# A change to a kernel

A Trainium2 kernel in raw Bass. Each change is traced through the code before it is run; then its result is given, and at the end why.

## The inputs

From the reference program:

~~~python
D_MODEL = 1024
BATCH = 1
SEQ = 256
DEPTH = 4
N_MIXERS = 3
HEAD_DIM = 64
RMS_EPS = 1e-6
NSA_HEADS = 16
NSA_GROUPS = 4
NSA_REP = NSA_HEADS // NSA_GROUPS
NSA_KV = NSA_GROUPS * HEAD_DIM
CMP_BLOCK = 32
CMP_STRIDE = 16
CMP_HIDDEN = 256
SLC_BLOCK = 64
SLC_TOPK = 16
WINDOW = 512
WIN_QBLOCK = 128
NSA_Q_CHUNK = 64
NSA_IN = NSA_HEADS * HEAD_DIM + 6 * NSA_KV + 3 * NSA_HEADS
NSA_SPLITS = [NSA_HEADS * HEAD_DIM + i * NSA_KV for i in range(7)]
MOBA_HEADS = 16
MOBA_BLOCK = 256
MOBA_TOPK = 3
MOBA_Q_CHUNK = 32
CONV_WIDTH = 3
D_FF = -(-8 * D_MODEL // (3 * 256)) * 256
DEPTH_2 = 2
GRID_W = 64
CTX_LEN = 256
Q_BLOCK = 128
ROPE_THETA = 10000.0
LN_EPS = 1e-5
D_FF_2 = 4 * D_MODEL
MLA_HEADS = 8
MLA_Q_RANK = 512
MLA_KV_RANK = 256
MLA_NOPE = 128
MLA_ROPE = 64
MLA_V = 128
NA_HEADS = 16
NA_HEAD_DIM = D_MODEL // NA_HEADS
NA_WIN_ROWS = 8
NA_WIN_COLS = 16
GQA_HEAD_DIM = 128
GQA_Q_HEADS = D_MODEL // GQA_HEAD_DIM
GQA_KV_HEADS = GQA_Q_HEADS // 4
def setup_inputs(seed=0):
    out = dict(first_inputs(seed))
    for name, value in second_inputs(seed + 1).items():
        if name != "x":
            out[name + "_2"] = value
    return out
def setup_inputs(seed=0):
    import zlib
    import numpy as np
    out = dict(_drawn_inputs(seed))
    spreads = {}
    factors = {'norm_final': 3.011,
     'nsa_cmp_pos_k': 6.396,
     'mla_q_norm_2': 8.0,
     'mla_kv_norm_2': 8.0,
     'na_b_qkv_2': 8.0,
     'na_rpb_2': 8.0}
    for name, (base, spread) in spreads.items():
        noise = np.random.default_rng([zlib.crc32(name.encode()), seed]).standard_normal(out[name].shape)
        drawn = base * np.exp(spread * noise) if base else spread * noise
        out[name] = __import__('jax').numpy.asarray(drawn.astype(out[name].dtype))
    for name, factor in factors.items():
        out[name] = (out[name] * factor).astype(out[name].dtype)
    return out
~~~

## The kernel

This version passes the check below. Parts that the changes do not touch are left out, as marked.

~~~python
from contextlib import ExitStack
import concourse.bass as bass
from concourse import mybir
from concourse.alu_op_type import AluOpType as ALU
import numpy as np
ACT = mybir.ActivationFunctionType
F32 = mybir.dt.float32
F32R = mybir.dt.float32r
AX_X = mybir.AxisListType.X
P = 128
D = 1024
S = 256
KD = D // P
# ... lines 14 to 32 left out
LAT = slice(S, 2 * S)
# ... lines 34 to 78 left out
GATE_UNITS = [n for n, (stage, j) in enumerate((stage, j) for stage, _ in PROGRAM for j in range(len(WIDTHS[stage])))
              if stage == "nsa" and j == 13]
HALF_FREED = [n for n, (stage, j) in enumerate((stage, j) for stage, _ in PROGRAM for j in range(len(WIDTHS[stage])))
# ... lines 82 to 84 left out
SMALL = {}
_at = 0
for _name, _width in [
    ("norm_mix", 4 * KD), ("rms_eps", 1), ("ident", P), ("ones", P), ("norm_ffn", 4 * KD), ("norm_final", KD), ("ada_b", MOD_TILES),
    ("ln1_g", 2 * KD), ("ln1_b", 2 * KD), ("ln2_g", 2 * KD), ("ln2_b", 2 * KD), ("q_norm", QR), ("kv_norm", KR),
    ("na_bq", KD), ("na_bk", KD), ("conv_w", 3 * KD), ("pos", 2 * 2 * CMP_BLOCK // 2), ("ln_eps", 1),
    ("zero", 1), ("valid", 2), ("cmp_mask", 2 * CS), ("causal", 2 * P),
    ("cos", S), ("sin", S),
]:
# ... lines 94 to 100 stand in the diff
    return "AD"[j % 2] if quarter < 3 else None
FIRST_SMALL = slice(0, SMALL["ones"].stop)
REST_SMALL = slice(SMALL["ones"].stop, N_SMALL)
class Counts:
    def __init__(self):
        self.n = {"unit": 0, "ada": 0, "A": 0, "D": 0, "E": 0, "mid": 0, "hid": 0, "relu": 0, "res": 0}
    def next(self, name):
        self.n[name] += 1
        return self.n[name] - 1
# ... lines 110 to 115 left out
def program(nc, weights, small, x_t, c_rows, ctx_t, na_bias, na_bv, out_t):
    with ExitStack() as ctx:
        def sem(name):
            return ctx.enter_context(nc.semaphore(name))
        def sb(name, shape, dt=F32):
            return ctx.enter_context(nc.sbuf_tensor(name, shape, dt))
# ... lines 122 to 125 left out
        X = sb("X", [P, KD, 2 * S])
# ... lines 127 to 157 left out
        r_row = sb("r_row", [P, S])
# ... lines 159 to 171 left out
        ps = ctx.enter_context(nc.psum_tensor("ps", [P, 8, 512], F32))
# ... lines 173 to 182 left out
        MEAN, TOK, SPREAD = 4, 5, 6
# ... lines 184 to 187 left out
        warm = sem("warm")
        small_loaded, rest_loaded, x_loaded = sem("small_loaded"), sem("rest_loaded"), [sem("x_loaded0"), sem("x_loaded1")]
        landed = [[sem(f"landed{i}_{h}") for h in range(2)] for i in range(SLOTS)]
        hi_split, lo_split = sem("hi_split"), sem("lo_split")
        unit_done, quarter_high = sem("unit_done"), sem("quarter_high")
        half_free = sem("half_free")
        mid_ready = sem("mid_ready")
        taken = {r: sem(f"taken_{r}") for r in "ADE"}
        c_loaded, c_late_loaded, ada_landed = sem("c_loaded"), sem("c_late_loaded"), [sem("ada_landed0"), sem("ada_landed1")]
        ada_sum, c_late_ready = sem("ada_sum"), sem("c_late_ready")
        res_sq, res_acc, sum_done = sem("res_sq"), sem("res_acc"), sem("sum_done")
        std_ready = sem("std_ready")
        ln = {e: sem(f"ln_{e}") for e in ("pair", "shift", "squared", "added", "summed", "mean", "totals", "var", "std",
                                          "recip", "spread")}
        recip_ready, spread_done = sem("recip_ready"), sem("spread_done")
        centered, x_norm = sem("centered"), sem("x_norm")
        normed, norm_hi, operand = sem("normed"), sem("norm_hi"), sem("operand")
        hid_f, hid_h, hid_ready = sem("hid_f"), sem("hid_h"), sem("hid_ready")
        low_copied, gate_scaled, silu_done = sem("low_copied"), sem("gate_scaled"), sem("silu_done")
        dve_step, act_step = sem("dve_step"), sem("act_step")
        att = {n: {e: sem(f"{n}_{e}") for e in ("s_ready", "s_taken", "exp_done", "p_ready", "t_ready",
                                                "t_taken", "pv_done", "o_hi", "o_ready")}
               for n in ("nsa0", "nsa1", "moba0", "mla0", "na0")}
        nsa_once = {e: sem(e) for e in ("gelu_t", "gates_t", "gates", "cmp_scores", "cmp_added", "cmp_shifted", "cmp_exp", "cmp_p", "cmp_t",
                                     "blocks_hi", "blocks_ready", "gelu_raw", "gelu", "gelu_ready")}
        nsa = [{e: sem(f"{e}{j}") for e in ("shifted", "blocks", "cmp_t_taken")} | nsa_once
               for j in range(2)]
        conv_hi, conv_ready = sem("conv_hi"), sem("conv_ready")
        ctx_loaded, rope_ready, mods_ready = sem("ctx_loaded"), sem("rope_ready"), sem("mods_ready")
        low = {e: sem(f"low_{e}") for e in ("squared", "totals", "std", "recip", "spread")}
        low_high = {e: sem(f"low_high_{e}") for e in ("q", "k", "pe")}
        low_split = {e: sem(f"low_split_{e}") for e in ("q", "k", "pe")}
        na_high = {e: sem(f"na_high_{e}") for e in "qk"}
# ... lines 221 to 226 stand in the diff
            if n > 0:
                eng.wait_ge(s, n)
        def raw(u, c):
            return w_raw[:, u % SLOTS, c]
        gate_at = 2 * GROUPS * CS * 2 + 2 * 2 * GROUPS * P
        gate_both = hid_lo[:, gate_at:gate_at + KD * 6 * HEADS].rearrange("p (k x c) -> p k x c", x=2, c=3 * HEADS)
        def split_parts(u, j):
            c = halves(UNIT_WIDTHS[u])[j]
            if u in GATE_UNITS and j == 1:
                return gate_both[:, :, 0, :], gate_both[:, :, 1, :], raw(u, c).rearrange("p (k c) -> p k c", c=3 * HEADS)
            return w_hi[:, u % SLOTS, c], w_lo[:, u % SLOTS, c], raw(u, c)
        def unit(cnt, rings, banks=None):
            u, made = cnt.next("unit"), []
            for j, ring in enumerate(rings):
# ... lines 241 to 255 left out
        def tail(cnt):
            units, made = [cnt.next("unit") for _ in range(2)], []
            for c in (CTX, LAT):
                for i, ring in enumerate("DA"):
# ... lines 260 to 373 left out
        c_act = [X[:, KD // 2 * j:KD // 2 * (j + 1), CTX] for j in range(2)]
# ... lines 375 to 382 left out
        LOW_RANK = (QR, KR)
# ... lines 384 to 387 left out
        mean_row = p_ring[:, 2, LAT]
# ... lines 389 to 401 left out
        block = ctx.enter_context(nc.Block())
        @block.sync
        def _(sp):
            def load(at):
                kind, n = STREAM[at]
                width = STREAM_WIDTHS[at]
                src = weights[:, at * UC:at * UC + width]
                if kind == "ada":
                    wait(sp, ada_sum, 4 + 2 * (n - 1))
                    if n == ADA_EARLY:
                        sp.wait_ge(att["mla0"]["o_ready"], MLA_H)
                    if n == MOD_LAST:
                        sp.wait_ge(att["na0"]["s_taken"], len(ITEMS["na0"]))
                    sp.dma_start(ada_w[:, n % 2, 0:width], src).then_inc(ada_landed[n % 2], 16)
                else:
                    for h, c in enumerate(halves(width)):
                        if h == 0 and n - SLOTS in HALF_FREED:
                            sp.wait_ge(half_free, HALF_FREED.index(n - SLOTS) + 1)
                        else:
                            wait(sp, unit_done, n - SLOTS + 1)
                        sp.dma_start(raw(n, c), src[:, c]).then_inc(landed[n % SLOTS][h], 16)
            load(0)
            x_rows = x_t.rearrange("(k p) t -> p k t", p=P)
            for h in range(2):
                tiles = slice(KD // 2 * h, KD // 2 * (h + 1))
                sp.dma_start(X[:, tiles, LAT], x_rows[:, tiles]).then_inc(x_loaded[h], 16)
            for at in range(1, len(STREAM)):
                load(at)
            out = out_t.rearrange("(k p) t -> p k t", p=P)
            for h in range(4):
                tiles = slice(2 * h, 2 * h + 2)
                sp.wait_ge(x_final, min(tiles.stop, END_SHARED))
                wait(sp, x_shared, tiles.stop - END_SHARED)
                sp.dma_start(out[:, tiles, :], X[:, tiles, LAT]).then_inc(stored, 16)
            sp.wait_ge(stored, 64)
        @block.tensor
        def _(pe):
            cnt = Counts()
            n = dict(tile=0, hid=0, ln=0, chain=0, squares=0, res=0, recip=0, unit=None, fresh=None)
# ... lines 441 to 454 left out
            def wide_lows(out, slot, tile, xs, stop=False):
                for k, x in enumerate(xs):
# ... lines 457 to 460 left out
            def wide_highs(out, slot, tile, xs, start, stop):
                for k, x in enumerate(xs):
# ... lines 463 to 471 left out
            def fm(out, slot, tile, xs, start=True, stop=True, tile_at=None):
                for k, x in enumerate(xs):
# ... lines 474 to 477 left out
            def tm(out, slot, cols, xs):
                for k, (xh, xl) in enumerate(xs):
# ... lines 480 to 491 left out
            def fm_unit(rings, xs, tile_at=None, each=False, between=None):
# ... lines 493 to 495 left out
                if (each or n["fresh"] is not None) and len(rings) == 2:
                    for j in range(2):
                        start_product(rings[j], made[j][1])
                    for k, x in enumerate(xs):
                        tile_at(k)
                        for j, (bank, p, (ready, _)) in enumerate(made):
# ... lines 502 to 507 left out
                for j, (bank, p, (ready, _)) in enumerate(made):
# ... lines 509 to 565 left out
            def out_units(src, tile_ready, between=None, begun=0, many=4, first="D"):
                for i in range(begun, many):
                    fm_unit(2 * ("D" if i else first), src, None if i else lambda k: pe.wait_ge(tile_ready, k + 1), i == 0,
                            between if i == 1 else None)
# ... lines 570 to 572 left out
            def layer_mean(c, bank):
                pe.wait_ge(ln["summed"], n["chain"])
                mm(ps[:, bank, 0:c.stop - c.start], ones, ln_sum[:, c], True, True).then_inc(ln["mean"], 1)
            def layer_totals(c, tok_bank, many):
                pe.wait_ge(ln["summed"], n["chain"])
# ... lines 578 to 587 left out
            def layer_spread(first, many, bank, at):
                pe.wait_ge(ln["recip"], n["chain"])
# ... lines 590 to 592 left out
                last.then_inc(ln["spread"], 1)
            def layer_sums(T):
                n["ln"] += 1
                n["chain"] += 1
                layer_totals(slice(0, T), TOK, KD)
                layer_mean(slice(0, T), MEAN)
                layer_spread(0, T // P, SPREAD, 0)
            def stream_mean(s_):
                n["chain"] += 1
# ... lines 602 to 617 left out
                        last = fm_tile(ps[:, q["bank"], 0:S], q["u"] % SLOTS, q["m"] * KD + k, xs[k], k == 0, k == KD - 1)
# ... lines 619 to 765 left out
            def run_nsa(j):
# ... lines 767 to 867 left out
                def value_piece(tt, piece, between=None):
# ... lines 869 to 875 left out
                    for k in range(many * piece, many * (piece + 1)):
# ... lines 877 to 879 left out
                        for t, (x, w) in enumerate([(xh, w_hi), (xl, w_hi), (xh, w_lo)]):
# ... lines 881 to 917 left out
            def run_moba(_):
# ... lines 919 to 934 left out
                def value_part(u, h, tt, p):
                    begin(u)
                    bank, many = BANK["A"] + p % 2, KD // 2
                    for k, (xh, xl) in enumerate(raw_tokens(tt)[many * h:many * (h + 1)]):
# ... lines 939 to 951 left out
                def lower_values():
                    u, made = unit(cnt, "AA")
                    for tt, (_, p, (ready, _)) in enumerate(made):
# ... lines 955 to 985 left out
                def out(tiles):
                    for k in tiles:
                        pe.wait_ge(m["o_ready"], k + 1)
                        for j, (bank, _, (ready, _)) in enumerate(out_made):
# ... lines 990 to 1009 left out
            def gate_up(j, xs):
                u, made = unit(cnt, "AD", pair_banks(j))
                begin(u)
                if j == 0:
                    for k, x in enumerate(xs):
                        operand_at(k)
                        for m, (bank, _, _) in enumerate(made if k < KD - 1 else ()):
# ... lines 1017 to 1019 left out
                    for m, (bank, p, (ready, _)) in enumerate(made):
# ... lines 1021 to 1025 left out
                for m, (bank, _, _) in enumerate(made):
                    wide_highs(ps[:, bank, :], u % SLOTS, m * KD, xs, True, False)
                for m, (bank, _, (ready, _)) in enumerate(made):
# ... lines 1029 to 1069 left out
            def by_stream(rings, hooks):
                units = [unit(cnt, r) for r in rings]
                for c in (CTX, LAT):
# ... lines 1073 to 1075 left out
                    for i, (u, made) in enumerate(units):
# ... lines 1077 to 1097 left out
            def low_spread(i):
# ... lines 1099 to 1101 left out
                last.then_inc(low["spread"], 1)
# ... lines 1103 to 1137 left out
            def run_mlp(i):
# ... lines 1139 to 1144 left out
                def plain_up():
# ... lines 1146 to 1149 left out
                    def arrives(k):
# ... lines 1151 to 1153 left out
                        if k == 5:
                            stay_busy(2)
                            n["ln"] += 1
                            n["chain"] += 1
                            layer_totals(slice(0, S), TOK, KD)
                            layer_mean(slice(0, S), MEAN)
                    def spreads(k):
                        if k == 2:
                            layer_spread(0, S // P, SPREAD, 0)
# ... lines 1163 to 1209 left out
                out_units(a, None, lambda: shift_mean(S), begun=1)
            pe.wait_ge(warm, 1)
            keep_warm(4)
            pe.wait_ge(small_loaded, 16)
            keep_warm(2)
            pe.wait_ge(hi_split, 2)
            keep_warm(1)
            pe.wait_ge(lo_split, 1)
            keep_warm(1)
# ... lines 1219 to 1224 stand in the diff
            n = dict(std=0, sum=0, tile=0, normed=0, ln=0, chain=0, squares=0, norm=0, low=0, step=0)
            def step(ins):
                ins.then_inc(act_step, 1)
                n["step"] += 1
            def split(u):
                for h in range(2):
                    wait(act, landed[u % SLOTS][h], 16 * (u // SLOTS + 1))
                    high, _, whole = split_parts(u, h)
                    nc.scalar.copy(high, whole).then_inc(hi_split, 1)
            def landed_half(u, j):
                wait(act, landed[u % SLOTS][j], 16 * (u // SLOTS + 1))
            def split_half(u, j):
                wait(act, landed[u % SLOTS][j], 16 * (u // SLOTS + 1))
                c = halves(UNIT_WIDTHS[u])[j]
                nc.scalar.copy(w_hi[:, u % SLOTS, c], raw(u, c)).then_inc(hi_split, 1)
# ... lines 1240 to 1244 left out
            def drain(dst, made, rows=slice(0, P), func=None, ring="A", **kw):
# ... lines 1246 to 1250 left out
                nc.scalar.activation(dst, src, func or ACT.Copy, **kw).then_inc(taken[ring], 1)
            def high_tile(dst, src):
# ... lines 1253 to 1255 left out
                nc.scalar.copy(dst, src).then_inc(norm_hi, 1)
            def raw_tile(k, gain):
                r = cnt.next("res")
                if gain is not None:
                    n["tile"] += 1
                    nc.scalar.activation(a_hi[:, k, CTX], X[:, k, LAT], ACT.Copy, scale=gain[:, k:k + 1]).then_inc(norm_hi, 1)
                wait(act, res_acc, r - 1)
                nc.scalar.activation(t_ring[:, r % 2, 0:S], X[:, k, LAT], ACT.Square).then_inc(res_sq, 1)
            def residual_tile(made, k, gain, ring="D"):
# ... lines 1265 to 1269 left out
            def residual_deviation():
                n["sum"] += 1
                act.wait_ge(sum_done, n["sum"])
                nc.scalar.activation(stat[:, 0:S // P], ps[:, STAT, 0:S // P], ACT.Sqrt, bias=col("rms_eps"), scale=1.0 / D
# ... lines 1274 to 1284 left out
            def layer_units(cols, T, layer, then=None, first="D"):
                n["ln"] += 1
                n["chain"] += 1
# ... lines 1288 to 1290 left out
                for i in range(4):
# ... lines 1292 to 1296 left out
                    for k in [[], [0, 1, 2, 3], [4, 5], [6, 7]][i]:
                        if k < 4:
                            act.wait_ge(centered, c0 + k + 1)
                        else:
                            act.wait_ge(taken["D"], made[k % 2][1] + 1)
                        wait(act, ln["added"], r0 + k - 1)
                        nc.scalar.activation(t_ring[:, k % 2, 0:T], X[:, k, cols], ACT.Square).then_inc(ln["squared"], 1)
                        if then:
                            if k == 0:
                                nc.scalar.copy(plain_hi[:, :, S:S + 1], mod_g[:, :, 0:1])
                                nc.scalar.copy(plain_hi[:, :, S + 1:PLAIN], mod_b[:, :, 0:1])
                            nc.scalar.activation(plain_hi[:, k, 0:S], X[:, k, cols], ACT.Copy, scale=mod_g[:, k, 0:1]
# ... lines 1309 to 1314 stand in the diff
                if then:
                    act.wait_ge(ln["mean"], n["chain"])
                    nc.scalar.activation(mean_row, ps[:, MEAN, 0:T], ACT.Copy, scale=-1.0 / D).then_inc(rows_ready, 1)
# ... lines 1318 to 1326 stand in the diff
                                             scale=col("ln2_g", layer * KD + k)).then_inc(x_final, 1)
            def stream_layer(ring="D"):
                n["ln"] += 1
                r0 = n["squares"]
                n["squares"] += KD + 4
                c0 = 4 * (n["ln"] - 1)
                def square(i, k, c):
                    wait(act, ln["added"], r0 + i - 1)
                    nc.scalar.activation(t_ring[:, i % 2, c], X[:, k, c], ACT.Square).then_inc(ln["squared"], 1)
# ... lines 1336 to 1338 left out
                def deviation(s_):
                    n["chain"] += 1
                    act.wait_ge(ln["var"], n["chain"])
                    nc.scalar.activation(ln_stat[:, 1, 2 * s_:2 * s_ + 2], ln_stat[:, 0, 2 * s_:2 * s_ + 2], ACT.Sqrt, bias=col("ln_eps")
                                         ).then_inc(ln["std"], 1)
                def modulated(k, c, side):
                    n["norm"] += 1
                    act.wait_ge(x_norm, n["norm"])
                    wait(act, operand, n["tile"] - 1)
                    t = turn_slot[k % 2]
                    nc.scalar.activation(t, X[:, k, c], ACT.Identity, bias=mod_b[:, k, side:side + 1], scale=mod_g[:, k, side:side + 1]
# ... lines 1350 to 1360 left out
                for i, q in enumerate(made[0:4]):
# ... lines 1362 to 1365 left out
                for k in range(KD):
                    if k == KD - 1:
                        landed_half(units[1] + 2, 0)
                        nc.scalar.copy(w_hi[:, (units[1] + 2) % SLOTS, first], raw(units[1] + 2, first)).then_inc(quarter_high, 1)
                    modulated(k, CTX, 1)
                nc.scalar.copy(w_hi[:, (units[1] + 2) % SLOTS, second], raw(units[1] + 2, second)).then_inc(hi_split, 1)
                split_half(units[1] + 2, 1)
                for i, q in enumerate(made[4:8]):
# ... lines 1374 to 1379 left out
            def attention(name, last_value):
                a, items = att[name], ITEMS[name]
                N = len(items) // 2
                for i in range(N + 2):
                    for x in range(2 * i, 2 * i + 2):
                        if i < N:
                            act.wait_ge(a["s_taken"], x + 1)
                            for r, (c, _) in enumerate(items[x]["rows"]):
                                last = nc.scalar.activation(p_slot[x % 4][:, c], p_slot[x % 4][:, c], ACT.Exp,
                                                            bias=negmax[:, x % 4, r:r + 1], scale=-1.0,
# ... lines 1390 to 1393 left out
                    for x in range(2 * i - 4, 2 * i - 2):
                        if 0 <= x and items[x]["last"]:
                            act.wait_ge(a["pv_done"], x + 1)
                            t = items[x]["tile"]
                            nc.scalar.copy(a_hi[:, t, :], ps[:, MLA_O[t % 2], :]).then_inc(a["o_hi"], 1)
                    b = i - 1
                    if 0 <= b < N:
# ... lines 1401 to 1403 left out
                        nc.scalar.copy(t_ring[:, 0:2, :].rearrange("p e (n r c) -> p r (e n) c", r=2, c=HD), turned).then_inc(a["t_taken"], 1)
            def pair_exps(name, i):
                act.wait_ge(att[name]["s_taken"], i + 1)
                rows, W = ITEMS[name][i]["rows"], WIDTH[name]
                for e in range(2):
                    for r, (c, _) in enumerate(rows):
                        at = p_pair(name, i)[:, e * W + c.start:e * W + c.stop]
                        x = len(rows) * e + r
                        last = nc.scalar.activation(at, at, ACT.Exp, bias=negmax[:, i % 4, x:x + 1], scale=-1.0,
                                                    accum_out=sums[:, i % 4, x:x + 1])
                last.then_inc(att[name]["exp_done"], 1)
            def pair_copy(name, b, banks):
# ... lines 1416 to 1419 left out
                nc.scalar.copy(t_pair(name, b).rearrange("p (n r c) -> p r n c", r=2, c=HD), turned).then_inc(att[name]["t_taken"], 1)
            def pair_high(name, b, banks):
                act.wait_ge(att[name]["pv_done"], b + 1)
                t = ITEMS[name][b]["tile"]
                nc.scalar.copy(a_hi[:, t, LAT], ps[:, banks[t % 2], 0:S]).then_inc(att[name]["o_hi"], 1)
# ... lines 1425 to 1446 left out
            def run_nsa(j):
# ... lines 1448 to 1471 left out
                def blocks_high(kv):
                    act.wait_ge(s["blocks"], kv + 3)
                    nc.scalar.copy(blk_hi[:, 16 * kv:16 * kv + 16, :], blk_n[:, 16 * kv:16 * kv + 16, :]).then_inc(s["blocks_hi"], 1)
                def sums_out(kv, u):
                    act.wait_ge(unit_done, u + 1)
                    nc.scalar.copy(gel_raw[:, kv * CMP_HIDDEN:(kv + 1) * CMP_HIDDEN], ps[:, CMP_SUM[kv], 0:CMP_HIDDEN]
# ... lines 1478 to 1498 left out
                for e in range(2):
                    for pair in range(2):
                        g = 2 * pair + e
                        ins = nc.scalar.copy(k_cmp[half(e), pair, e * CS:(e + 1) * CS], ps[half(e), bank, g * CS:(g + 1) * CS])
# ... lines 1503 to 1505 left out
                nc.scalar.copy(gates_t, ps[0:6 * HEADS, bank, 0:S]).then_inc(taken["A"], 1)
                ahead(u)
                act.wait_ge(s["gates_t"], j + 1)
                for tt in range(2):
                    ins = nc.scalar.activation(gate[:, tt, :], ps[:, GATE_BANK, tt * 3 * HEADS:(tt + 1) * 3 * HEADS], ACT.Sigmoid,
                                               scale=stat[:, tt:tt + 1])
# ... lines 1512 to 1518 left out
                def window_values(tt):
                    bank, p, (ready, count) = made[tt]
                    wait(act, ready, count)
                    nc.scalar.activation(v_sb[:, tt, KV:2 * KV], ps[:, bank, 0:KV], ACT.Copy, scale=stat[:, tt:tt + 1]
                                         ).then_inc(taken["D"], 1)
                def beside(i):
                    if i == 0:
                        act.wait_ge(s["cmp_shifted"], j + 1)
                        nc.scalar.activation(cmp_s, cmp_s, ACT.Exp, scale=HD ** -0.5).then_inc(s["cmp_exp"], 1)
                    if i == 1:
                        window_values(0)
                def behind(i):
                    if i == 1:
                        window_values(1)
                        act.wait_ge(s["cmp_t"], j + 1)
                        for b in range(2):
                            nc.scalar.copy(v_sb[:, 2, b * 512:(b + 1) * 512], ps[:, PAIR_T[b], :]).then_inc(s["cmp_t_taken"], 1)
# ... lines 1536 to 1539 left out
            def run_moba(_):
                def exps(i):
                    pair_exps("moba0", i)
                def copy(i):
                    pair_copy("moba0", i, MOBA_T)
                def high(i):
                    pair_high("moba0", i, MOBA_O)
                def evict(made, tt, unit_col):
                    bank, p, (ready, count) = made[tt]
                    wait(act, ready, count)
                    nc.scalar.activation(v_sb[:, tt, unit_col:unit_col + 2 * KV], ps[:, bank, :], ACT.Copy, scale=stat[:, tt:tt + 1]
# ... lines 1551 to 1553 left out
                for i in range(6):
                    if i > 0:
                        copy(i - 1)
                    exps(i)
                    skip("AA")
                copy(5)
# ... lines 1560 to 1565 left out
                copy(6)
# ... lines 1567 to 1577 left out
                copy(7)
# ... lines 1579 to 1584 left out
            def run_conv(_):
                skip("AD", KD)
                for i in range(4):
                    u, made = next_unit("DD")
                    for k in (2 * i, 2 * i + 1):
                        act.wait_ge(taken["D"], made[k % 2][1] + 1)
                        nc.scalar.copy(by_hi[:, k, :], conv_out[:, k, :]).then_inc(conv_hi, 1)
                    ahead(u)
                mixer_ends(col("norm_ffn", 2 * KD, KD), "A")
            def run_ffn(i):
# ... lines 1595 to 1598 left out
                def gate_up(j):
# ... lines 1600 to 1605 left out
                    nc.scalar.copy(low_slot, ps[:, at, S:2 * S]).then_inc(low_copied, 1)
# ... lines 1607 to 1611 left out
                    nc.scalar.copy(hid_hi[:, (h - h0) * S:(h - h0 + 1) * S], t_ring[:, h % 2, 0:S]).then_inc(hid_h, 1)
# ... lines 1613 to 1616 left out
                def down(k):
# ... lines 1618 to 1625 left out
                    nc.scalar.copy(down_low, ps[:, bank, S:2 * S]).then_inc(low_copied, 1)
# ... lines 1627 to 1638 left out
                def context_tile(k):
# ... lines 1640 to 1643 left out
                    nc.scalar.activation(norm_slot[k % 2], ctx_raw[:, k, :], ACT.Identity, bias=mods(0, 0, k, 1), scale=mods(0, 1, k, 1)
# ... lines 1645 to 1652 left out
            def run_enter(_):
                split(cnt.n["unit"] + 2)
                for k in range(KD):
                    n["norm"] += 1
                    act.wait_ge(x_norm, n["norm"])
                    wait(act, operand, n["tile"] - 1)
                    nc.scalar.activation(norm_slot[k % 2], X[:, k, LAT], ACT.Identity, bias=mods(0, 0, k, 0), scale=mods(0, 1, k, 0)
                                         ).then_inc(normed, 1)
                    high_tile(a_hi[:, k, LAT], norm_slot[k % 2])
            def run_mla(_):
# ... lines 1663 to 1665 left out
                def low_tiles(made, ring, dst, gain):
                    for m in range(2):
# ... lines 1668 to 1670 left out
                        nc.scalar.activation(dst[:, m, :], ps[:, bank, :], ACT.Copy, scale=gain[:, m:m + 1]).then_inc(norm_hi, 1)
# ... lines 1672 to 1677 left out
                def low_deviation(i):
                    act.wait_ge(low["totals"], i + 1)
                    nc.scalar.activation(low_stat[:, i, :], ps[:, LOW_TOK, 4 * i:4 * i + 4], ACT.Sqrt, bias=col("rms_eps"),
                                         scale=1.0 / (P * LOW_RANK[i])).then_inc(low["std"], 1)
# ... lines 1682 to 1685 left out
                low_tiles(made, "D", cq_hi[:, 2:4, :], col("q_norm", 2, 2))
# ... lines 1687 to 1694 left out
                for i in range(2):
                    u, made = next_unit("AAAA")
                    for m in range(4):
                        act.wait_ge(taken["A"], made[m][1] + 1)
                        nc.scalar.copy(a_hi[:, 4 * i + m, :], q_sb[:, 4 * i + m, :]).then_inc(low_high["q"], 1)
# ... lines 1700 to 1704 left out
                for h in range(MLA_H):
                    act.wait_ge(taken["A"], made[h][1] + 1)
                    nc.scalar.copy(k_hi[:, h, :], k_sb[:, h, :]).then_inc(low_high["k"], 1)
                vu, made = next_unit("D" * 8)
                def value(i):
# ... lines 1710 to 1712 left out
                    nc.scalar.activation(v_sb[:, tt, 512 * c:512 * c + 512], ps[:, bank, :], ACT.Copy, scale=low_stat[:, 1, tt:tt + 1]
                                         ).then_inc(taken["D"], 1)
                for i in range(7):
                    value(i)
                    if i <= QR:
                        act.wait_ge(rope_ready, QR + 1)
                        nc.scalar.copy(pe_hi[i], pe_sb[:, i, :]).then_inc(low_high["pe"], 1)
# ... lines 1720 to 1725 left out
            def run_mlp(i):
# ... lines 1727 to 1739 left out
                def plain_up(j):
                    u, _ = next_unit(PLAIN_RINGS[j])
                    ahead(u)
                    for m in range(2):
# ... lines 1744 to 1753 left out
                        nc.scalar.copy(last_hi[k], y).then_inc(hid_h, 1)
                def modulated(k):
                    n["norm"] += 1
                    act.wait_ge(x_norm, n["norm"])
                    wait(act, operand, n["tile"] - 1)
                    t = plain_out[k % 2]
                    nc.scalar.activation(t, X[:, k, LAT], ACT.Identity, bias=mod_b[:, k, 0:1], scale=mod_g[:, k, 0:1]).then_inc(normed, 1)
# ... lines 1761 to 1782 left out
            def run_na(_):
# ... lines 1784 to 1799 left out
                for i in range(4):
                    u, made = next_unit("AA")
                    for m in range(2):
# ... lines 1803 to 1805 left out
                        scaled_q = dict(scale=HD ** -0.5, bias=col("na_bq", k))
# ... lines 1807 to 1827 left out
        @block.vector
        def _(dve):
            cnt = Counts()
            n = dict(std=0, spread=0, tile=0, ln=0, ln_stream=0, chain=0, squares=0, step=0, norm=0, low=0, low_part=0)
            v = nc.vector
            def step(ins):
                ins.then_inc(dve_step, 1)
                n["step"] += 1
            def sync():
                dve.wait_ge(dve_step, n["step"])
# ... lines 1838 to 1871 left out
            def residual_deviation(inverted=False):
                if not inverted:
                    residual_reciprocal()
                n["spread"] += 1
                dve.wait_ge(spread_done, n["spread"])
            def norm_row(inverted=False):
                residual_deviation(inverted)
                step(v.tensor_copy(r_row[:, :], ps[:, STAT, 0:S]))
                sync()
            def raw_low(k, gain):
# ... lines 1882 to 1885 left out
                v.scalar_tensor_tensor(a_lo[:, k, CTX], X[:, k, LAT], gain[:, k:k + 1], a_hi[:, k, CTX].bitcast(F32),
                                       ALU.mult, ALU.subtract).then_inc(operand, 1)
            def scaled(made, dst, ring="A"):
                bank = ready(made)
                return v.tensor_tensor(dst, ps[:, bank, 0:S], r_row[:, :], ALU.mult).then_inc(taken[ring], 1)
# ... lines 1891 to 1905 left out
            def layer_scales(gname, bname, layer, next_layer, chunk):
                g, b = col(gname, layer * KD, KD), col(bname, layer * KD, KD)
                j = (next_layer * ADA_CHUNKS + chunk) * KD
                shift, scale = mod[:, j:j + KD, :], mod[:, j + KD:j + 2 * KD, :]
                step(v.tensor_tensor(mod_g[:, :, :], scale, g.unsqueeze(2).to_broadcast([P, KD, 2]), ALU.mult))
                step(v.tensor_tensor(mod_b[:, :, :], scale, b.unsqueeze(2).to_broadcast([P, KD, 2]), ALU.mult))
# ... lines 1912 to 1915 left out
            def scale_residual(k, cols):
                step(v.tensor_scalar(X[:, k, cols], X[:, k, cols], alpha_g[:, k:k + 1], alpha_b[:, k:k + 1], ALU.mult, ALU.add))
# ... lines 1918 to 1927 left out
            def layer_begins(res, cols, T, r0, first="D", split_ahead=True):
                total = ln_sum[:, 0:T]
                def residual(k, m, ring="D"):
                    bank = ready(m)
                    for c, s_ in HALVES if cols == ALL else [(LAT, 0)]:
                        src = ps[:, bank, c] if cols == ALL else ps[:, bank, 0:S]
                        last = v.scalar_tensor_tensor(X[:, k, c], src, mods(*res, k, s_), X[:, k, c], ALU.mult, ALU.add)
                    last.then_inc(taken[ring], 1)
                def shifted(k):
                    return v.scalar_tensor_tensor(X[:, k, cols], ps[:, STAT, 0:T], -1.0 / (2 * P), X[:, k, cols], ALU.mult, ALU.add)
# ... lines 1938 to 1941 left out
                v.tensor_tensor(total, X[:, 0, cols], X[:, 1, cols], ALU.add).then_inc(ln["pair"], 1)
# ... lines 1943 to 1955 left out
                step(v.tensor_tensor(total, X[:, 2, cols], X[:, 3, cols], ALU.add))
# ... lines 1957 to 1961 left out
            def layer_variance(tokens, bank):
                n["chain"] += 1
                many = tokens.stop - tokens.start
                mean, second = ln_stat[:, 1, tokens], ln_stat[:, 0, tokens]
                dve.wait_ge(ln["totals"], n["chain"])
                step(v.tensor_scalar(mean, ps[:, bank, 0:many], 1.0 / D, None, ALU.mult))
                sync()
                step(v.tensor_tensor(mean, mean, mean, ALU.mult))
                sync()
                v.scalar_tensor_tensor(second, ps[:, bank, 4:4 + many], 1.0 / D, mean, ALU.mult, ALU.subtract).then_inc(ln["var"], 1)
                dve.wait_ge(ln["mean"], n["chain"])
            def layer_recip(tokens):
                dve.wait_ge(ln["std"], n["chain"])
                v.reciprocal(ln_stat[:, 2, tokens], ln_stat[:, 1, tokens]).then_inc(ln["recip"], 1)
            def layer_units(res, cols, T, then=None, first="D"):
# ... lines 1977 to 1982 left out
                def plain_low(k):
# ... lines 1984 to 1987 left out
                    v.scalar_tensor_tensor(plain_lo[:, k, 0:S], X[:, k, cols], mod_g[:, k, 0:1], plain_hi[:, k, 0:S].bitcast(F32),
                                           ALU.mult, ALU.subtract).then_inc(plain_ready, 1)
                for i in range(2, 4):
# ... lines 1991 to 2001 left out
                    for m in range(2):
# ... lines 2003 to 2006 left out
                        ins = v.tensor_tensor(total, total, X[:, k + m, cols], ALU.add)
# ... lines 2008 to 2015 left out
                    if i < 3:
                        ahead(u)
                    if then:
                        for q in (2, 3) if i == 2 else (6, 7):
                            plain_low(q)
                tokens = slice(0, T // P)
                if then:
                    ahead(u)
                    layer_variance(tokens, TOK)
# ... lines 2025 to 2048 stand in the diff
                wait(dve, hi_split, 2 * u + j + 1)
                c = halves(UNIT_WIDTHS[u])[j]
                minus(w_lo[:, u % SLOTS, c], raw(u, c), w_hi[:, u % SLOTS, c]).then_inc(lo_split, 1)
            def stream_layer(res, ring="D"):
                sync()
                n["ln"] += 1
                r0 = n["squares"]
                n["squares"] += KD + 4
                _, shifted = layer_begins(res, ALL, 2 * S, r0, ring)
# ... lines 2058 to 2062 left out
                def arrives(q):
                    wait(dve, *q["ready"])
                    x = X[:, q["k"], q["c"]]
                    v.scalar_tensor_tensor(x, ps[:, q["bank"], 0:S], mods(*res, q["k"], int(q["c"] == CTX)), x, ALU.mult, ALU.add
                                           ).then_inc(taken[q["ring"]], 1)
                def counted(i, q):
# ... lines 2069 to 2071 left out
                    ins = v.tensor_tensor(total, total, X[:, q["k"], q["c"]], ALU.add)
# ... lines 2073 to 2077 left out
                def center(k, s_):
                    x = X[:, k, (CTX, LAT)[s_]]
                    step(v.scalar_tensor_tensor(x, ps[:, STREAM_BANKS[s_][0], 0:S], -1.0 / D, x, ALU.mult, ALU.add))
                def normalized(k, s_):
                    x = X[:, k, (CTX, LAT)[s_]]
                    n["norm"] += 1
                    v.tensor_tensor(x, x, ps[:, STREAM_BANKS[s_][2], S:2 * S], ALU.mult).then_inc(x_norm, 1)
# ... lines 2085 to 2089 left out
                def stream(s_, beside):
                    tokens = slice(2 * s_, 2 * s_ + 2)
                    dve.wait_ge(ln["mean"], n["chain"] + 1)
                    center(0, s_)
                    center(1, s_)
                    layer_variance(tokens, STREAM_BANKS[s_][1])
                    center(2, s_)
                    center(3, s_)
                    layer_recip(tokens)
                    beside(-1)
                    for k in range(4, KD):
                        center(k, s_)
                    dve.wait_ge(ln["spread"], n["chain"])
# ... lines 2103 to 2109 left out
                for i, q in enumerate(made[0:4]):
# ... lines 2111 to 2141 left out
            def mixer_ends(gain, first="D"):
                step(v.memset(sq_sum, 0.0))
                sync()
                for i in range(4):
                    ring = first if i == 0 else "D"
                    u, made = next_unit(2 * ring)
                    for m in range(2):
                        bank = ready(made[m])
                        k = 2 * i + m
                        v.tensor_tensor(X[:, k, LAT], ps[:, bank, 0:S], X[:, k, LAT], ALU.add).then_inc(taken[ring], 1)
# ... lines 2152 to 2155 left out
            def pair_reduce(name, i, banks, bias=False):
# ... lines 2157 to 2161 left out
                for e in range(2):
# ... lines 2163 to 2165 left out
                    for r, (c, mask) in enumerate(rows):
# ... lines 2167 to 2171 left out
            def pair_normalize(name, b):
# ... lines 2173 to 2183 left out
                for e in range(2):
                    for r, (c, _) in enumerate(rows):
# ... lines 2186 to 2209 left out
            def attention(name):
# ... lines 2211 to 2213 left out
                for i in range(N + 2):
                    if i < N:
# ... lines 2216 to 2218 left out
                        for x in range(2 * i, 2 * i + 2):
                            for r, (c, mask) in enumerate(items[x]["rows"]):
# ... lines 2221 to 2223 left out
                        for x in range(2 * i, 2 * i + 2):
# ... lines 2225 to 2228 left out
                            for r, (c, _) in enumerate(items[x]["rows"]):
# ... lines 2230 to 2465 left out
                    v.tensor_tensor(conv_z[:, k, :], ps[:, bank, 0:S], c, ALU.mult).then_inc(taken["D"], 1)
# ... lines 2467 to 2489 left out
                        v.tensor_tensor(y, ps[:, bank, 0:S], y, ALU.mult).then_inc(taken["D"], 1)
# ... lines 2491 to 2496 left out
            def run_ffn(i):
# ... lines 2498 to 2507 left out
                def gate_up(j):
# ... lines 2509 to 2514 left out
                    v.tensor_tensor(both[:, 0], both[:, 0], r_row[:, :], ALU.mult).then_inc(gate_scaled, 1)
# ... lines 2516 to 2518 left out
                    v.tensor_tensor(y, both[:, 0], both[:, 1], ALU.mult).then_inc(taken["D"], 1)
# ... lines 2520 to 2545 left out
                    v.tensor_tensor(x, x, total, ALU.add).then_inc(taken["D"], 1)
# ... lines 2547 to 2565 left out
            def run_enter(_):
                norm_row()
                split(cnt.n["unit"] + 2)
                for k in range(KD + 1):
                    if k < KD:
                        v.scalar_tensor_tensor(X[:, k, LAT], X[:, k, LAT], col("norm_final", k), r_row[:, :], ALU.mult, ALU.mult
                                               ).then_inc(x_norm, 1)
# ... lines 2573 to 2581 left out
                dve.wait_ge(x_norm, n["norm"])
# ... lines 2583 to 2585 left out
            def run_mla(_):
# ... lines 2587 to 2603 left out
                def low_rows(i):
                    dve.wait_ge(low["spread"], i + 1)
# ... lines 2606 to 2614 left out
                low_tiles(0, made, "D", cq_hi[:, 2:4, :], cq_lo[:, 2:4, :], col("q_norm", 2, 2))
# ... lines 2616 to 2688 left out
            def run_mlp(i):
# ... lines 2690 to 2716 left out
                def plain_up(j):
                    u, made = next_unit(PLAIN_RINGS[j])
                    if j == 0:
                        dve.wait_ge(rows_ready, 2)
# ... lines 2721 to 2723 left out
                    for m in range(2):
# ... lines 2725 to 2732 left out
                        v.tensor_tensor(z, z, r_row[:, :], ALU.mult).then_inc(plain_scaled, 1)
# ... lines 2734 to 2737 left out
                def normalize(k):
# ... lines 2739 to 2741 left out
                    v.tensor_tensor(X[:, k, LAT], X[:, k, LAT], r_row[:, :], ALU.mult).then_inc(x_norm, 1)
# ... lines 2743 to 2746 left out
                for at in range(3):
                    for q in range(4):
# ... lines 2749 to 2754 left out
                        if i == 1 and at == 2:
                            if q == 0:
                                dve.wait_ge(x_norm, n["norm"])
# ... lines 2758 to 2976 left out
    for at, (kind, _) in enumerate(STREAM):
# ... lines 2978 to 2995 left out
~~~

## The check

Each version is built for the chip and then run in the instruction-level simulator with its race detector on. The run must end, and the outputs must be finite and agree with the reference within bounds. A version can fail by a data race, a semaphore race, a deadlock, NaN or inf, wrong values, a read of memory that it has not written, or a refusal by the build. The simulator fills memory that was never written with NaN and refuses most reads of bytes that still belong to an earlier tile.

## Change 1, to the kernel above

~~~diff
--- before.py
+++ after.py
@@ -94,7 +94,8 @@
     SMALL[_name] = slice(_at, _at + _width)
     _at += _width
 N_SMALL = _at
-END_SHARED = 6
+END_SHARED = 5
+POOL_FIRST = 6
 PLAIN = S + 2
 PLAIN_RINGS = ["AA", "DD", "AA", "DD"]
 def last_ring(quarter, j):
@@ -221,6 +222,7 @@
         na_split = {e: sem(f"na_split_{e}") for e in "qk"}
         bias_loaded = [sem(f"bias_loaded{i}") for i in range(4)]
         plain_high, plain_ready, rows_ready = sem("plain_high"), sem("plain_ready"), sem("rows_ready")
+        pool_centered, pool_scaled = sem("pool_centered"), sem("pool_scaled")
         plain_scaled, plain_relu = sem("plain_scaled"), sem("plain_relu")
         bv_loaded, stored, x_final, x_shared = sem("bv_loaded"), sem("stored"), sem("x_final"), sem("x_shared")
         def wait(eng, s, n):
@@ -1219,6 +1221,16 @@
             run = dict(nsa=run_nsa, ffn=run_ffn, moba=run_moba, conv=run_conv, enter=run_enter, mla=run_mla, mlp=run_mlp, na=run_na)
             for stage_name, arg in PROGRAM:
                 run[stage_name](arg)
+        @block.gpsimd
+        def _(pool):
+            shared = [X[:, k, LAT] for k in range(POOL_FIRST, KD)]
+            pool.wait_ge(rows_ready, 3)
+            for x in shared:
+                nc.gpsimd.tensor_tensor(x, x, mean_row, ALU.add).then_inc(pool_centered, 1)
+            pool.wait_ge(rows_ready, 4)
+            for i, x in enumerate(shared):
+                pool.wait_ge(pool_centered, i + 1)
+                nc.gpsimd.tensor_tensor(x, x, r_row[:, :], ALU.mult).then_inc(pool_scaled, 1)
         @block.scalar
         def _(act):
             cnt = Counts()
@@ -1309,6 +1321,9 @@
                                                  ).then_inc(plain_high, 1)
                 if then:
                     ahead(u)
+                else:
+                    act.wait_ge(ln["mean"], n["chain"])
+                    nc.scalar.activation(mean_row, ps[:, MEAN, 0:T], ACT.Copy, scale=-1.0 / D).then_inc(rows_ready, 1)
                 act.wait_ge(ln["var"], n["chain"])
                 nc.scalar.activation(ln_stat[:, 1, 0:T // P], ln_stat[:, 0, 0:T // P], ACT.Sqrt, bias=col("ln_eps")
                                      ).then_inc(ln["std"], 1)
@@ -1318,9 +1333,10 @@
                     act.wait_ge(ln["spread"], n["chain"])
                     nc.scalar.copy(r_row[:, :], ps[:, SPREAD, 0:T]).then_inc(rows_ready, 1)
                 else:
+                    act.wait_ge(ln["spread"], n["chain"])
+                    nc.scalar.copy(r_row[:, :], ps[:, SPREAD, 0:T]).then_inc(rows_ready, 1)
                     ahead(u)
                     x0 = n["norm"]
-                    n["norm"] += KD
                     for k in range(END_SHARED):
                         act.wait_ge(x_norm, x0 + k + 1)
                         nc.scalar.activation(X[:, k, cols], X[:, k, cols], ACT.Identity, bias=col("ln2_b", layer * KD + k),
@@ -2025,24 +2041,23 @@
                     layer_recip(tokens)
                     return
                 def center(k):
-                    return v.scalar_tensor_tensor(X[:, k, cols], ps[:, MEAN, 0:T], -1.0 / D, X[:, k, cols], ALU.mult, ALU.add)
+                    return v.tensor_tensor(X[:, k, cols], X[:, k, cols], mean_row, ALU.add)
                 layer_variance(tokens, TOK)
+                dve.wait_ge(rows_ready, 3)
                 step(center(0))
                 step(center(1))
                 layer_recip(tokens)
                 for k in range(2, 6):
                     step(center(k))
-                dve.wait_ge(ln["spread"], n["chain"])
+                dve.wait_ge(rows_ready, 4)
                 sync()
-                n["norm"] += KD
-                for k in range(KD):
-                    if k + 6 < KD:
-                        step(center(k + 6))
-                    if k == 6:
-                        sync()
-                    v.tensor_tensor(X[:, k, cols], X[:, k, cols], ps[:, SPREAD, 0:T], ALU.mult).then_inc(x_norm, 1)
+                n["norm"] += POOL_FIRST
+                for k in range(POOL_FIRST):
+                    v.tensor_tensor(X[:, k, cols], X[:, k, cols], r_row[:, :], ALU.mult).then_inc(x_norm, 1)
                 dve.wait_ge(x_norm, n["norm"])
                 for k in range(END_SHARED, KD):
+                    if k >= POOL_FIRST:
+                        dve.wait_ge(pool_scaled, k - POOL_FIRST + 1)
                     v.tensor_scalar(X[:, k, cols], X[:, k, cols], col("ln2_g", KD + k), col("ln2_b", KD + k), ALU.mult, ALU.add
                                     ).then_inc(x_shared, 1)
             def split_half(u, j):
~~~

### Trace

1. The diff in order.
 - Constants: `END_SHARED` goes from 6 to 5, and `POOL_FIRST = 6` is new.
 - Semaphores: `pool_centered` and `pool_scaled` are new.
 - A new GpSimd block adds `mean_row` to X tiles 6 and 7 (LAT), then multiplies them by `r_row`.
 - ScalarE, `else` of `if then`: waits `ln["mean"]`, reads PSUM bank MEAN (4), writes `mean_row`, raises `rows_ready`.
 - ScalarE, second `else`: waits `ln["spread"]`, reads bank SPREAD (6), writes `r_row`, raises `rows_ready`; `n["norm"] += KD` goes.
 - VectorE: centring reads `mean_row`, scaling reads `r_row`, tiles 6 and 7 leave these loops, and the tail waits on `pool_scaled`.

2. Constants and the store. SP waits `x_final >= min(tiles.stop, 5)` and `wait(sp, x_shared, tiles.stop - 5)`; `wait` skips n <= 0.
 - h=0: x_final 2, no shared wait. h=1: x_final 4, none.
 - h=2 (tiles 4, 5): x_final 5, x_shared 1. h=3 (tiles 6, 7): x_final 5, x_shared 3.
 - ScalarE raises `x_final` for k = 0..4, giving 5. VectorE raises `x_shared` for `range(5, 8)`, giving 3 in the order 5, 6, 7.
 Value 1 covers tile 5 and value 3 covers tiles 6 and 7, so every store waits for its own tiles.

3. Are the constants 3 and 4 of `rows_ready` right? The `then` path raises it once for `mean_row` and once for `r_row`; the MLP's `dve.wait_ge(rows_ready, 2)` agrees. The `else` path uses `ln2_g`/`ln2_b` with `KD + k` on VectorE, hence layer 1, and raises `x_final`, which SP treats as a single run. The order is therefore 1, 2 (plain path), then 3 (`mean_row`), 4 (`r_row`). All four printed increments come from ScalarE in program order, and the Trainium skill's TensorE page calls that engine's queue strict FIFO. The value 3 cannot be met by the wrong write.

4. Could the new waits form a cycle? Trace of the final norm:
 - PE: `layer_totals`, then `layer_mean`, each behind `ln["summed"]`; then `layer_spread` behind `ln["recip"]`.
 - ScalarE: waits mean, writes `mean_row` (3), waits `ln["var"]`, writes std, waits spread, writes `r_row` (4).
 - VectorE: waits totals, raises var, waits mean, waits `rows_ready` 3, centres 0 and 1, waits std for the reciprocal, raises recip, centres 2..5, waits `rows_ready` 4.
 Mean needs no VectorE step behind its wait for `rows_ready` 3. Var is raised before VectorE waits for 3. Std needs mean and var; recip needs `rows_ready` 3 and std; spread needs recip. The chain runs forward. GpSimd feeds only the tail wait `pool_scaled`, and its own waits are 3 and 4. No cycle is present.

5. Do the new ScalarE writes hit live bytes? `mean_row = p_ring[:, 2, LAT]`. Its printed writer is the earlier plain path, whose VectorE consumers run before the MLP output. The new write waits `ln["mean"]`, raised by a PE matmul issued after the output products and after VectorE's sums over all the updated tiles. The earlier multiplies by `r_row` raise `plain_scaled` and `x_norm`, on which the MLP's later work is built. TensorE matmuls complete in program order, so operand reads of any `p_ring` bytes in the output products precede the mean matmul too. Lines 384 to 401, with other possible views of `p_ring`, are left out, but a view used by those products is covered by the same edge. `r_row` is written later still, after spread.

6. PSUM. Does ScalarE's read of bank 4 meet another engine? VectorE's `layer_variance` reads TOK, bank 5, meanwhile. The old VectorE reads of MEAN and SPREAD are gone, leaving only the wait on mean. The `r_row` copy reads bank 6 after `ln["spread"]`, which sits on the last spread matmul. VectorE is then centring from SBUF alone. Nothing shares a bank at the same time.

7. GpSimd against X. Tiles 6 and 7 were last written by VectorE's residual and shift work, and read by ScalarE's Square and VectorE's sum. GpSimd starts at `rows_ready` 3, which ScalarE raises after its Squares, behind mean, behind summed, which takes in the sum over tiles 6 and 7. All earlier accesses are ordered. After that VectorE centres 0..5 and scales 0..5 only: `range(2, 6)` and `range(POOL_FIRST)`. ScalarE's affine touches 0..4. No tile has two owners at the same time: tiles 0..4 pass to ScalarE behind `x_norm`, and tiles 6 and 7 to VectorE's tail behind `pool_scaled`.

8. GpSimd within itself. The first loop raises `pool_centered` to 1 for tile 6 and 2 for tile 7; the second waits 1 and 2 before the matching multiply. That supplies the wait the Trainium skill's GPSIMD page asks for between Pool instructions. The wait for `rows_ready` 4 guards `r_row`. Operands are fp32 SBUF [128, 256], with no PSUM operand, so the engine's restriction is kept. Writing in place over the first input is elementwise at identical addresses.

9. VectorE tail. After `rows_ready` 4, `sync()` waits all six centring steps, then six multiplies raise `x_norm`. `n["norm"] += 6` matches six increments, and `dve.wait_ge(x_norm, n["norm"])` closes tile 5's read after write. k=6 waits `pool_scaled` 1, k=7 waits 2, the two increments in tile order. The old `sync()` at k == 6 guarded centring of 6 and 7, now GpSimd's job. ScalarE waits `x0 + 1 .. x0 + 5`, all reached by the six. Its dropped `n["norm"] += KD` would matter only to a later ScalarE norm; this branch produces the final output and `x0` is taken first.

10. Values. Old: `-mean_sum / D + X`. New: ScalarE stores `-mean_sum / D` through Copy with `scale=-1.0 / D`, then an fp32 add. Sign and factor agree. `r_row` is a copy of the spread bank, so the products are unchanged. T is S = 256, matching the row widths, and no SBUF tensor is added.

11. Weighing. The riskiest new access is GpSimd's in-place work on X tiles 6 and 7, between the sums and VectorE's affine. `pool.wait_ge(rows_ready, 3)` closes its start, and `dve.wait_ge(pool_scaled, k - POOL_FIRST + 1)` its end. Next is the reuse of `mean_row`, closed by `act.wait_ge(ln["mean"], n["chain"])`, with its hidden aliases a small remainder. The forecast is that the version passes.

Verdict before the run: it passes the check (chance of passing: 86 in 100).

### Result

The version passed the check. It also gave the right result on a Trainium2 chip.

## Why change 1 passed

A near version failed with a data race:

~~~text
PsumBankConflict: PSUM bank conflict (core 0): Activation READ(ps) and the earlier DVE READ(ps) both use PSUM bank 4, partitions 0-31, and nothing orders them: the earlier instruction is DVE instruction #3500 and engine Activation is only synchronized with DVE instructions through #3495.
[cut]
~~~

From that version to this one:

~~~diff
--- before.py
+++ after.py
@@ -2042,6 +2042,7 @@
                     return
                 def center(k):
-                    return v.scalar_tensor_tensor(X[:, k, cols], ps[:, MEAN, 0:T], -1.0 / D, X[:, k, cols], ALU.mult, ALU.add)
+                    return v.tensor_tensor(X[:, k, cols], X[:, k, cols], mean_row, ALU.add)
                 layer_variance(tokens, TOK)
+                dve.wait_ge(rows_ready, 3)
                 step(center(0))
                 step(center(1))
@@ -2049,9 +2050,9 @@
                 for k in range(2, 6):
                     step(center(k))
-                dve.wait_ge(ln["spread"], n["chain"])
+                dve.wait_ge(rows_ready, 4)
                 sync()
                 n["norm"] += POOL_FIRST
                 for k in range(POOL_FIRST):
-                    v.tensor_tensor(X[:, k, cols], X[:, k, cols], ps[:, SPREAD, 0:T], ALU.mult).then_inc(x_norm, 1)
+                    v.tensor_tensor(X[:, k, cols], X[:, k, cols], r_row[:, :], ALU.mult).then_inc(x_norm, 1)
                 dve.wait_ge(x_norm, n["norm"])
                 for k in range(END_SHARED, KD):
~~~

The change could most easily have broken in PSUM. ScalarE now reads bank 4 (MEAN) into `mean_row` and bank 6 (SPREAD) into `r_row`, and VectorE used to read those same banks directly. It holds because `center` now adds `mean_row` from SBUF behind `dve.wait_ge(rows_ready, 3)`, and the scaling multiplies by `r_row[:, :]` behind `dve.wait_ge(rows_ready, 4)`. That leaves ScalarE as the only reader of those two banks in this phase.

The near version kept VectorE's `ps[:, MEAN, 0:T]` in `center`. Both engines were then released by the same `ln["mean"]` with no order between them. Its message says this: an Activation read and an earlier DVE read of bank 4, partitions 0-31, with Activation synchronised with DVE only through #3495 and not through #3500. The message prints no code lines; #3500 is likely a `center` and the Activation read likely the `mean_row` copy. The same shape stood at bank 6, but the printed part of the message does not show it.

The deciding rule is in the message and in the Trainium skill's PSUM page: two engines must not touch one bank and quadrant at the same time, and two reads count.

The trace in hindsight. The forecast was right. Step 6 decided it: "The old VectorE reads of MEAN and SPREAD are gone", leaving TOK, bank 5, to VectorE. Step 8 stretches the page it cites: that page asks for a wait where a different core wrote the partitions, and here both Pool instructions cover the same 128 partitions, so each core reads its own. `pool.wait_ge(pool_centered, i + 1)` still orders each multiply behind its add. The recounts of `x_final` 5, `x_shared` 3, `x_norm` 6 and `pool_scaled` 1 and 2 agree with the code. Step 5 rested on left-out lines for other views of `p_ring` and for earlier readers of `mean_row`; step 7 rested partly on left-out lines for what `ln["summed"]` covers. The passing run, with its race detector, settles those doubts for the simulator, and the right result on the chip agrees.

To carry over. When a second engine starts copying a PSUM bank to SBUF, check that every other engine's reads of that bank are moved to the copy or ordered against it, since two unordered reads of one bank and quadrant also conflict.
